# A change to a kernel

A Trainium2 kernel in raw Bass. Each change is traced through the code before it is run; then its result is given, and at the end why.

## The inputs

From the reference program:

~~~python
D_MODEL = 1024
BATCH = 1
SEQ = 512
DEPTH = 1
ATTN_HEADS = 8
HEAD_DIM = 64
ATTN_WIDTH = ATTN_HEADS * HEAD_DIM
MOBA_BLOCK = 256
MOBA_TOPK = 3
MOBA_QCHUNK = 128
REL_BUCKETS = 32
REL_MAX_DISTANCE = 2048
GMLP_WIDTH = D_MODEL // 2
GMLP_GROUPS = 8
GMLP_GROUP_DIM = GMLP_WIDTH // GMLP_GROUPS
GMLP_CHUNK = 128
PEER_HEADS = 8
PEER_NKEYS = 128
PEER_EXPERTS = PEER_NKEYS * PEER_NKEYS
PEER_QDIM = 128
PEER_HALF = PEER_QDIM // 2
PEER_TOPK = 16
PEER_TOKCHUNK = 128
IN_WIDTH = 3 * ATTN_WIDTH + 2 * GMLP_WIDTH + 2 * D_MODEL
NORM_EPS = 1e-6
NEG_INF = -1e30
kernel_name = "hybrid_moba_gmlp_peer_block"
_drawn_inputs = setup_inputs
def setup_inputs(seed: int = 0) -> dict:
    key = jax.random.key(seed)
    ks = jax.random.split(key, 24)
    f32 = jnp.float32
    L = DEPTH
    def nrm(k, shape, scale):
        return jax.random.normal(k, shape, f32) * scale
    return {
        "x": nrm(ks[0], (BATCH, SEQ, D_MODEL), 1.0),
        "c": nrm(ks[1], (BATCH, D_MODEL), 1.0),
        "ada_w": nrm(ks[2], (L, D_MODEL, 6 * D_MODEL), 0.5 * D_MODEL ** -0.5),
        "ada_b": nrm(ks[3], (L, 6 * D_MODEL), 0.02),
        "pre_g1": 1.0 + nrm(ks[4], (L, D_MODEL), 0.02),
        "post_g1": 1.0 + nrm(ks[5], (L, D_MODEL), 0.02),
        "w_in": nrm(ks[6], (L, D_MODEL, IN_WIDTH), D_MODEL ** -0.5),
        "gmlp_ln_g": 1.0 + nrm(ks[7], (L, GMLP_WIDTH), 0.02),
        "gmlp_ln_b": nrm(ks[8], (L, GMLP_WIDTH), 0.02),
        "gmlp_w_s": nrm(ks[9], (L, GMLP_GROUPS, GMLP_CHUNK, GMLP_CHUNK), GMLP_CHUNK ** -0.5),
        "gmlp_b_s": 1.0 + nrm(ks[10], (L, GMLP_GROUPS, GMLP_CHUNK), 0.02),
        "rel_bias": nrm(ks[11], (REL_BUCKETS, ATTN_HEADS), 0.5),
        "w_branch_attn": nrm(ks[12], (L, ATTN_WIDTH, D_MODEL), ATTN_WIDTH ** -0.5),
        "w_branch_gmlp": nrm(ks[13], (L, GMLP_WIDTH, D_MODEL), GMLP_WIDTH ** -0.5),
        "w_out": nrm(ks[14], (L, D_MODEL, D_MODEL), D_MODEL ** -0.5),
        "pre_g2": 1.0 + nrm(ks[15], (L, D_MODEL), 0.02),
        "post_g2": 1.0 + nrm(ks[16], (L, D_MODEL), 0.02),
        "peer_w_query": nrm(ks[17], (L, D_MODEL, PEER_HEADS * PEER_QDIM), D_MODEL ** -0.5),
        "peer_sub_keys": nrm(ks[18], (L, 2, PEER_NKEYS, PEER_HALF), PEER_HALF ** -0.5),
        "peer_u": nrm(ks[19], (L, PEER_EXPERTS, D_MODEL), D_MODEL ** -0.5),
        "peer_v": nrm(ks[20], (L, PEER_EXPERTS, D_MODEL), D_MODEL ** -0.5),
    }
def setup_inputs(seed=0):
    import zlib
    import numpy as np
    out = dict(_drawn_inputs(seed))
    spreads = {}
    factors = {'gmlp_ln_g': 3.466, 'gmlp_ln_b': 3.648, 'gmlp_b_s': 2.87, 'post_g2': 8.0}
    for name, (base, spread) in spreads.items():
        noise = np.random.default_rng([zlib.crc32(name.encode()), seed]).standard_normal(out[name].shape)
        drawn = base * np.exp(spread * noise) if base else spread * noise
        out[name] = jnp.asarray(drawn.astype(out[name].dtype))
    for name, factor in factors.items():
        out[name] = (out[name] * factor).astype(out[name].dtype)
    return out
~~~

## The kernel

This version passes the check below. Parts that the changes do not touch are left out, as marked.

~~~python
from contextlib import ExitStack
import math
import numpy as np
import concourse.bass as bass
from concourse import mybir
P = 128
D = 1024
S = 512
NT = S // P
KD = D // P
HALF = 512
H, DH = 8, 64
AW = H * DH
GW = D // 2
G, GD = 8, 64
BUCKETS, MAX_DIST = 32, 2048
PH, NK, QD = 8, 128, 128
TOPK = 16
EPS = 1e-6
NEG = -1e30
LOWEST = -3.0e38
F32 = mybir.dt.float32
F32R = mybir.dt.float32r
U32 = mybir.dt.uint32
ALU = mybir.AluOpType
ACT = mybir.ActivationFunctionType
AX = mybir.AxisListType.X
N_ADA, N_IN = 6 * D // HALF, (3 * AW + 2 * GW + 2 * D) // HALF
BLK_ADA, BLK_IN = 0, N_ADA
BLK_BRANCH = BLK_IN + N_IN
BLK_OUT = BLK_BRANCH + 2
BLK_QUERY = BLK_OUT + 2
N_BLK = BLK_QUERY
RING = 3
GRP = 4
DT = NT - 1
DS = DT * P
STEP = 4
N_STEP = NK // STEP
HEAD_TICKS = 23
def bucket_onehot():
    n = (S - 1) - np.arange(2 * S)
    exact = BUCKETS // 2
    nf = np.maximum(n, exact).astype(np.float32)
    large = exact + (np.log(nf / np.float32(exact)) / np.float32(math.log(MAX_DIST / exact))
                     * np.float32(BUCKETS - exact)).astype(np.int32)
    b = np.where(n < exact, n, np.minimum(large, BUCKETS - 1))
    hot = (np.arange(BUCKETS)[:, None] == b[None, :]) & (n >= 0)[None, :]
    return np.concatenate([hot, (n < 0)[None, :]]).astype(np.float32)
GATE_BLK = 5
def gate_jobs(a, b):
    return [("in", GATE_BLK + n // 4, n % 4) for n in range(a, b)]
def gates_before(h):
    at = 4 + 2 * h if h < 4 else 8 + h
    return gate_jobs(at, at + 1)
def gates_behind(h):
    return gate_jobs(5 + 2 * h, 6 + 2 * h) if h < 4 else []
JOBS = {}
# ... lines 59 to 78 left out
        JOBS[_n] = len(JOBS)
NORMS = [(0, t) for t in range(NT)] + [(1, 0), (1, 1), (2, 0), (2, 1), (1, 2), (1, 3), (2, 2), (2, 3)] \
    + [(3, t) for t in range(NT)]
NORM_NO = {norm: n + 1 for n, norm in enumerate(NORMS)}
def build(nc, x, c, ada_w, ada_b, rows_g, w_in, ln_gb, w_s, b_s, rel, w_branch, w_out, w_query, keys,
  u_exp, u_by_key, v_exp, hot, ident_in, anti_in, out):
    bias_dram = nc.dram_tensor("bias_scratch", [H, 2 * S], F32, kind="Internal").ap()
    ctx = ExitStack()
    with ctx:
        def sb(name, shape, dt=F32):
            return ctx.enter_context(nc.sbuf_tensor(name, shape, dt))
        def sem(name):
            return ctx.enter_context(nc.semaphore(name))
        base_byte = -(-nc.sbuf_base // 64) * 64
        def at(name, kb, shape, dt=F32):
            t = nc.alloc_sbuf_tensor_at(name, shape, dt, offset=base_byte + int(kb * 1024))
            return t[tuple(slice(None) for _ in shape)]
# ... lines 96 to 103 left out
        small = at("small", 34, [P, 256])
        ident = at("ident", 35, [P, P])
        nat = at("nat", 35.5, [P, NT, D])
        bias = at("bias", 35.5, [P, H, S])
# ... lines 108 to 113 left out
        kT = at("kT", 143.5, [P, NT, S])
# ... lines 115 to 126 left out
        acc0 = at("acc0", 28, [P, D])
        skb = at("skb", 32, [P, 2 * NK])
        junk2 = at("junk2", 87.5, [P, D])
        picks = at("picks", 91.5, [P, NT, 3, P])
        h2T = at("h2T", 119.5, [P, KD, S])
        wq = at("wq", 135.5, [P, 2, KD, HALF])
        cur = at("cur", 167.5, [P, 2, NK])
        cand = at("cand", 168.5, [P, TOPK, TOPK])
        match = at("match", 169.5, [P, 2 * TOPK, TOPK])
        spot = at("spot", 171.5, [P, 512])
# ... lines 137 to 141 left out
        best = spot[:, 96:112]
        best_i = spot[:, 112:128].bitcast(U32)
        pair_i = spot[:, 128:160].bitcast(U32).rearrange("p (a k) -> p a k", a=2)
        pair_f = spot[:, 160:192]
        iota_f = spot[:, 192:208]
        esum, einv = spot[:, 208:216], spot[:, 216:224]
        expd = spot[:, 224:352]
        shifted = spot[:, 352:480]
        split_at = 183.5
        h2_hi = at("h2_hi", split_at, [P, KD, DS], F32R)
        h2_lo = at("h2_lo", split_at + 12, [P, KD, DS], F32R)
        picksT = at("picksT", 175.5, [P, 3, DS])
        idx0 = at("idx0", 180, [P, P], U32)
        gate0 = at("gate0", 180.5, [P, P])
        hot1 = at("hot1", 163.5, [P, 2, 4, P])
        hot2 = at("hot2", 167.5, [P, 2, 4, P])
        lane_i = at("lane_i", 174.5, [P, P], mybir.dt.int32)
        lane = at("lane", 175, [P, P])
        staged = [at("staged0", 35.5, [P, NK, P]), at("staged1", 99.5, [P, NK, P])]
# ... lines 161 to 178 left out
        def mod(row):
            return gate2[:, :] if row == 5 else mods5[:, row, :]
        def cols(a, n=1):
            return small[:, a:a + n]
        sumsq, ms, rstd = (lambda k, t: cols(4 * k + t)), (lambda k, t: cols(16 + 4 * k + t)), \
            (lambda k, t: cols(32 + 4 * k + t))
        mhalf = cols(48)
        bs = cols(52, G)
        bn, mv = (lambda t: cols(60 + 6 * t, 6)), (lambda t: cols(84 + 2 * t, 2))
        v_ms, v_rstd = (lambda t: cols(92 + t)), (lambda t: cols(96 + t))
        mx, nmx, rsum, rinv = (lambda h, i: cols(100 + 4 * (h % 4) + i)), (lambda h, i: cols(116 + 4 * (h % 4) + i)), \
# ... lines 190 to 193 left out
        def prob(h, i):
            at = [0, 128, 384, 768][i]
            return probs[:, h % 2, at:at + P * (i + 1)]
        banks = [ctx.enter_context(nc.psum_tensor(f"bank{i}", [P, HALF], F32)) for i in range(8)]
        bank_full = [sem(f"bank_full{i}") for i in range(8)]
        bank_free = [sem(f"bank_free{i}") for i in range(8)]
        def bank(*job):
            return banks[JOBS[job] % 8]
        def take(eng, *job):
            eng.wait_ge(bank_full[JOBS[job] % 8], JOBS[job] // 8 + 1)
            return bank(*job)
        def free(*job):
            return bank_free[JOBS[job] % 8]
        def last_of(jobs):
            return {n % 8: n // 8 + 1 for n in sorted(JOBS[job] for job in jobs)}
        def stored(eng, *jobs):
            for b, n in last_of(jobs).items():
                eng.wait_ge(bank_free[b], n)
        def multiplied(eng, *jobs):
            for b, n in last_of(jobs).items():
                eng.wait_ge(bank_full[b], n)
        def group(kind):
            return [j for j in JOBS if j[0] == kind]
        x_in = [sem(f"x_in{t}") for t in range(NT)]
# ... lines 218 to 222 left out
        cond_exp, cond_ready, sq_ready, rstd_ready, pool_const, pool_chain, dve_chain = (
            sem(n) for n in ("cond_exp", "cond_ready", "sq_ready", "rstd_ready", "pool_const", "pool_chain",
                             "dve_chain"))
        h_ready, v_var, v_rs, v_normed, ws_masked, yg_ready, max_ready, exp_ready, p_ready = (
            sem(n) for n in ("h_ready", "v_var", "v_rs", "v_normed", "ws_masked", "yg_ready", "max_ready",
                             "exp_ready", "p_ready"))
        merged, x_new, h2_ready, idx_ready, shift_ready, soft_ready, dots_ready, gelu_ready = (
            sem(n) for n in ("merged", "x_new", "h2_ready", "idx_ready", "shift_ready", "soft_ready",
                             "dots_ready", "gelu_ready"))
        wq_in, expd_ready, h2_hi_done, h2_lo_done, picks_ready, hot_ready, hot_used, w_full, w_staged = (
            sem(n) for n in ("wq_in", "expd_ready", "h2_hi_done", "h2_lo_done", "picks_ready", "hot_ready",
                             "hot_used", "w_full", "w_staged"))
        picked, merge_read, own_gelu_done, y_taken = (
            sem(n) for n in ("picked", "merge_read", "own_gelu_done", "y_taken"))
        w_stored = [sem(f"w_stored{i}") for i in range(2)]
# ... lines 238 to 246 left out
        dve_tick, dve_passed, pool_passed = sem("dve_tick"), sem("dve_passed"), sem("pool_passed")
        w_dram = nc.dram_tensor("w_scratch", [P, NK, DS], F32, kind="Internal").ap()
        DS_GROUPS = P // 4
        v_rows_by = v_exp.rearrange("(i b) d -> b i d", b=NK)
        def turn(j, q):
            return j // STEP + 1
        class Blocks:
            def __init__(self, array, axis):
                self.array, self.axis = array, axis
            def __getitem__(self, b):
                at_b = slice(b, b + 1) if isinstance(b, int) else bass.ds(b, 1)
                if self.axis == 0:
                    return self.array[at_b].rearrange("o p n -> (o p) n")
                return self.array[:, at_b].rearrange("p o n -> p (o n)")
        u_blocks, v_blocks, w_rows = Blocks(u_by_key, 0), Blocks(v_rows_by, 0), Blocks(w_dram, 1)
        def sp_regions_free(eng):
            eng.wait_ge(w_stored[1], 16)
        def blk(n):
            return ring[:, n % RING]
# ... lines 266 to 309 left out
            def load(q, b):
                sp.dma_start(u_raw[:, q].rearrange("p k e -> p (k e)"), u_blocks[b]).then_inc(u_raw_in[q], 16)
                sp.dma_start(v_raw[:, q], v_blocks[b]).then_inc(v_raw_in[q], 16)
                sp.dma_start(w_row[:, q], w_rows[b]).then_inc(w_row_in[q], 16)
# ... lines 314 to 317 left out
            def refill(n, q):
                b = n * STEP + q
                sp.wait_ge(u_lo_done, b + 1)
                sp.wait_ge(v_lo_done, b + 1)
                sp.wait_ge(gated_done, b + 1)
                load(q, b + STEP)
# ... lines 324 to 334 left out
        def _(pool):
            chain = [0]
            def link(ins):
                chain[0] += 1
                ins.then_inc(pool_chain, 1)
                pool.wait_ge(pool_chain, chain[0])
            def norm(k, t):
                pool.wait_ge(sq_ready, NORM_NO[k, t])
                link(pool.tensor_scalar(ms(k, t), sumsq(k, t), 1.0 / D, EPS, ALU.mult, ALU.add))
                pool.tensor_tensor(rstd(k, t), ms(k, t), mhalf, ALU.pow).then_inc(rstd_ready, 1)
# ... lines 345 to 365 left out
            pool.dma_start(skb, keys).then_inc(keys_in, 16)
            for k, t in NORMS[NT:3 * NT]:
                norm(k, t)
            link(pool.iota(lane_i, pattern=[[1, P]], base=0, channel_multiplier=0))
            pool.tensor_copy(lane, lane_i).then_inc(pool_const, 1)
            def gather(table, rows, ix, signal):
                for s in range(GRP):
                    pool.indirect_dma_start(out=rows[:, s], out_offset=None, in_=table,
                                            in_offset=bass.IndirectOffsetOnAxis(ap=ix[:, s:s + 1], axis=0))\
                        .then_inc(signal, 16)
            def group_of(n):
                return idx0[:, n * GRP:(n + 1) * GRP] if isinstance(n, int) else idx0[:, bass.ds(n * GRP, GRP)]
            multiplied(pool, *group("h2T"))
            pool.wait_ge(idx_ready, 1)
            sp_regions_free(pool)
            pool.tensor_copy(idx_u, group_of(0)).then_inc(idx_u_set, 1)
# ... lines 382 to 386 left out
            def next_rows(n):
                pool.wait_ge(u_rows_used, n + 1)
                pool.nop().then_inc(pool_passed, 1)
                pool.tensor_copy(idx_u, group_of(n + 1)).then_inc(idx_u_set, 1)
                pool.wait_ge(idx_u_set, n + 2)
                pool.nop().then_inc(pool_passed, 1)
                gather(u_exp, u_rows, idx_u, u_rows_in)
                pool.wait_ge(v_rows_used, n + 1)
                pool.nop().then_inc(pool_passed, 1)
                pool.tensor_copy(idx_v, group_of(n + 1)).then_inc(idx_v_set, 1)
                pool.wait_ge(idx_v_set, n + 2)
                pool.nop().then_inc(pool_passed, 1)
                gather(v_exp, v_rows, idx_v, v_rows_in)
            with pool.Fori(0, N_STEP - 1) as n:
# ... lines 401 to 404 left out
        def _(pe):
            def start(*job):
                if JOBS[job] >= 8:
                    pe.wait_ge(free(*job), JOBS[job] // 8)
                return bank(*job)
            def full(last, *job):
                last.then_inc(bank_full[JOBS[job] % 8], 1)
            def arrived(n):
                pe.wait_ge(blk_in[n % RING], 16 * (n // RING + 1))
                return blk(n)
            def product(job, pairs):
                o = start(*job)
                for k, (a, b) in enumerate(pairs):
                    last = pe.matmul(o[:, :], a, b, start=(k == 0), stop=(k == len(pairs) - 1))
                full(last, *job)
            def transposes(job, blocks):
                o = start(*job)
                for k, a in enumerate(blocks):
                    last = pe.transpose(o[:, k * P:(k + 1) * P], a, ident[:, :])
                full(last, *job)
# ... lines 425 to 444 left out
            def project(*jobs):
                for _, b, j in jobs:
                    w = arrived(BLK_IN + b)
                    cut = slice(j * P, (j + 1) * P)
                    product(("in", b, j), [(w[:, k, cut], hT[:, k, :]) if b < 2 else (hT[:, k, cut], w[:, k, :])
                                           for k in range(KD)])
            def logits(h):
                r0 = DH * (h % 2)
                for i in range(NT):
                    o = start("s", h, i)
                    w = P * (i + 1)
                    full(pe.matmul(o[:, 0:w], qT[r0:r0 + DH, h // 2, i * P:(i + 1) * P],
                                   kT[r0:r0 + DH, h // 2, 0:w], start=True, stop=True), "s", h, i)
# ... lines 458 to 501 left out
            def mixer_out(t):
                stored(pe, ("mT", t, 0), ("mT", t, 1))
                for f in range(2):
                    product(("y", t, f), [(mT[:, k, t * P:(t + 1) * P], wo[f][:, k, :]) for k in range(KD)])
            mixer_out(0)
            mixer_out(1)
            pe.wait_ge(wq_in, 32)
            pe.wait_ge(keys_in, 16)
            for t in range(NT):
                cut = slice(t * P, (t + 1) * P)
                pe.wait_ge(h2_ready, t + 1)
                for f in range(2):
                    rows = h2_0 if t == 0 else h2[:, t]
# ... lines 515 to 529 left out
                    full(last, "sc", t, q)
                if t + 2 < NT:
                    mixer_out(t + 2)
            for t in range(1, NT):
                pe.wait_ge(picks_ready, t + 1)
                transposes(("kT", t), [picks[:, t, a, :] for a in range(3)])
            stored(pe, *[j for j in JOBS if JOBS[j] >= len(JOBS) - 8])
            def spread(g, r):
                pe.wait_ge(hot_ready, g + 1)
                if isinstance(g, int):
                    if g >= 2:
                        pe.wait_ge(w_staged, g - 1)
                else:
                    pe.wait_ge(w_staged, g - 1)
                for j in range(4):
                    last = pe.matmul(banks[6 + r][:, j * P:(j + 1) * P], hot1[:, r, j], hot2[:, r, j],
                                     start=True, stop=True)
                last.then_inc(w_full, 1)
            for g in range(2):
                spread(g, g)
            with pe.Fori(1, DT * DS_GROUPS // 2) as m:
                for r in range(2):
                    spread(m * 2 + r, r)
            def first(j, r):
                pe.wait_ge(u_lo_done, j + 1)
                if not isinstance(j, int) or j >= 2:
                    pe.wait_ge(gel_done, j - 1)
                o = banks[6 + r][:, 0:DS]
                for k in range(KD):
                    pe.matmul(o, u_hi[:, r, k], h2_hi[:, k], start=(k == 0), stop=False)
                    pe.matmul(o, u_hi[:, r, k], h2_lo[:, k], start=False, stop=False)
                    last = pe.matmul(o, u_lo[:, r, k], h2_hi[:, k], start=False, stop=(k == KD - 1))
                last.then_inc(a_full, 1)
            def second(j, r):
                pe.wait_ge(v_lo_done, j + 1)
                pe.wait_ge(g_lo_done, j + 1)
                is_first, is_last = (isinstance(j, int) and j == n for n in (0, NK - 1))
                for t in range(DT):
                    cut = slice(t * P, (t + 1) * P)
                    for f in range(2):
                        o, half = banks[2 * t + f][:, :], slice(f * HALF, (f + 1) * HALF)
                        pe.matmul(o, g_hi[:, r, cut], v_hi[:, r, half], start=is_first, stop=False)
                        pe.matmul(o, g_hi[:, r, cut], v_lo[:, r, half], start=False, stop=False)
                        last = pe.matmul(o, g_lo[:, r, cut], v_hi[:, r, half], start=False, stop=is_last)
                last.then_inc(v_done, 1)
            pe.wait_ge(w_staged, DT * DS_GROUPS)
            pe.wait_ge(h2_lo_done, 1)
            first(0, 0)
            for q in range(STEP):
# ... lines 579 to 589 left out
        def _(act):
            def quads(a, t, f):
                return a[:, 4 * f:4 * f + 4, t * P:(t + 1) * P]
            def four(o):
                return o[:, :].rearrange("p (k t) -> p k t", k=4)
            def squares(k, t, a, spare):
                if NT * k + t:
                    act.wait_ge(sq_ready, NT * k + t)
                act.activation(spare, a, ACT.Square, accum_out=sumsq(k, t)).then_inc(sq_ready, 1)
# ... lines 599 to 626 left out
            def gates(jobs):
                for _, b, j in jobs:
                    o = take(act, "in", b, j)
                    gate, f = (ga, b - 5) if b < 7 else (gg, b - 7)
                    act.activation(gate[:, j, f * HALF:(f + 1) * HALF], o[:, :], ACT.Tanh, scale=0.5)\
                        .then_inc(free("in", b, j), 1)
            def soft(h):
                for i in range(NT):
                    act.wait_ge(max_ready, NT * h + i + 1)
                    act.activation(prob(h, i), prob(h, i), ACT.Exp, bias=nmx(h, i), accum_out=rsum(h, i))\
                        .then_inc(exp_ready, 1)
# ... lines 638 to 644 left out
            for h in range(H):
# ... lines 646 to 658 left out
                o = take(act, "pv", h)
                act.activation(yaT[r0:r0 + DH, h // 2, :], o[r0:r0 + DH, :], ACT.Copy).then_inc(free("pv", h), 1)
            for t in range(NT):
                for f in range(2):
                    if (t, f) == (0, 0):
                        multiplied(act, ("pv", H - 1))
                    o = take(act, "mT", t, f)
                    act.activation(quads(mT, t, f), four(o), ACT.Copy, scale=0.5).then_inc(free("mT", t, f), 1)
            def mixer_out(t):
                for f in range(2):
                    o = take(act, "y", t, f)
                    act.activation(nat[:, t, f * HALF:(f + 1) * HALF], o[:, :], ACT.Copy)\
                        .then_inc(free("y", t, f), 1)
                stored(act, ("y", t, 0), ("y", t, 1))
            sq = [NT]
            def squares_of(k, t, a, spare):
                act.wait_ge(sq_ready, sq[0])
                act.activation(spare, a, ACT.Square, accum_out=sumsq(k, t)).then_inc(sq_ready, 1)
                sq[0] += 1
            def x_squares(t):
                act.wait_ge(x_new, t + 1)
                squares_of(2, t, xr[:, t, :], junk2)
            act.wait_ge(p_ready, NT * H)
# ... lines 682 to 688 left out
            for t in range(NT):
                for f in range(2):
                    o = take(act, "h2T", t, f)
                    act.activation(quads(h2T, t, f), four(o), ACT.Copy).then_inc(free("h2T", t, f), 1)
                if t:
                    multiplied(act, *[("sc", t - 1, q) for q in range(4)])
                for f in range(2):
                    o = take(act, "pq", t, f)
                    act.activation(pqT[:, 4 * f:4 * f + 4, :], four(o), ACT.Copy).then_inc(free("pq", t, f), 1)
                if t >= 2:
                    act.wait_ge(picked, t - 1)
                else:
                    act.wait_ge(merge_read, 1)
                for q in range(4):
                    o = take(act, "sc", t, q)
                    act.activation(scores[:, t % 2, 2 * q:2 * q + 2, :], o[:, :].rearrange("p (e k) -> p e k", e=2),
                                   ACT.Copy).then_inc(free("sc", t, q), 1)
                if t + 2 < NT:
                    mixer_out(t + 2)
                    squares_of(1, t + 2, nat[:, t + 2, :], junk2)
                if t:
                    act.wait_ge(picked, t)
                    act.activation(expd, shifted, ACT.Exp).then_inc(expd_ready, 1)
                if 2 <= t + 1 < NT:
                    x_squares(t + 1)
            act.wait_ge(picked, NT)
            act.activation(expd, shifted, ACT.Exp).then_inc(expd_ready, 1)
            act.wait_ge(picks_ready, NT)
            act.activation(h2_hi, h2T[:, :, P:S], ACT.Copy).then_inc(h2_hi_done, 1)
            for t in range(1, NT):
                o = take(act, "kT", t)
                act.activation(picksT[:, :, (t - 1) * P:t * P], o[:, 0:3 * P].rearrange("p (a t) -> p a t", a=3),
                               ACT.Copy).then_inc(free("kT", t), 1)
            def stage(g, r, t, at_token):
                act.wait_ge(w_full, g + 1)
                o = banks[6 + r][:, :].rearrange("p (t b) -> p b t", t=4)
                tokens = slice(at_token, at_token + 4) if isinstance(at_token, int) else bass.ds(at_token, 4)
                act.activation(staged[t % 2][:, :, tokens], o, ACT.Copy).then_inc(w_staged, 1)
            for t in range(DT):
                if t == 0:
                    multiplied(act, *group("kT"))
                if t == 1:
                    act.wait_ge(h2_lo_done, 1)
                if t == 2:
                    act.wait_ge(w_stored[0], 16)
                with act.Fori(0, DS_GROUPS // 2) as m:
                    for r in range(2):
                        stage(m * 2 + (t * DS_GROUPS + r), r, t, m * 8 + 4 * r)
            def u_high(j, q):
                r = q % 2
                act.wait_ge(u_raw_in[q], 16 * turn(j, q))
                if not isinstance(j, int) or j >= 2:
                    act.wait_ge(a_full, j - 1)
                act.activation(u_hi[:, r], u_raw[:, q], ACT.Copy).then_inc(u_hi_done, 1)
            def v_high(j, q):
                r = q % 2
                act.wait_ge(v_raw_in[q], 16 * turn(j, q))
                if not isinstance(j, int) or j >= 2:
                    act.wait_ge(v_done, j - 1)
                act.activation(v_hi[:, r], v_raw[:, q], ACT.Copy).then_inc(v_hi_done, 1)
            def block_step(b, q):
                r = q % 2
                act.wait_ge(a_full, b + 1)
                if not isinstance(b, int) or b >= 2:
                    act.wait_ge(gated_done, b - 1)
                act.activation(gel[:, r], banks[6 + r][:, 0:DS], ACT.Gelu_apprx_tanh).then_inc(gel_done, 1)
                if not isinstance(b, int) or b + 2 < NK:
                    u_high(b + 2, (q + 2) % STEP)
                act.wait_ge(gated_done, b + 1)
                if not isinstance(b, int) or b >= 2:
                    act.wait_ge(v_done, b - 1)
                act.activation(g_hi[:, r], gated[:, r], ACT.Copy).then_inc(g_hi_done, 1)
                if not isinstance(b, int) or b + 1 < NK:
                    v_high(b + 1, (q + 1) % STEP)
            def own_gelu(n):
                act.wait_ge(u_rows_used, n + 1)
                act.activation(dots_gelu, dots, ACT.Gelu_apprx_tanh).then_inc(own_gelu_done, 1)
# ... lines 766 to 792 left out
        def _(dve):
            chain = [0]
            def link(ins):
                chain[0] += 1
                ins.then_inc(dve_chain, 1)
                dve.wait_ge(dve_chain, chain[0])
# ... lines 799 to 846 left out
            def biased(h):
                if h >= 2:
                    multiplied(dve, *[("pT", h - 2, i) for i in range(NT)])
                for i in range(NT):
                    o = take(dve, "s", h, i)
                    w = P * (i + 1)
                    link(dve.tensor_tensor_reduce(out=prob(h, i), in0=o[:, 0:w], in1=bias[:, h, S - w:S], scale=1.0,
                                                  scalar=LOWEST, op0=ALU.add, op1=ALU.max, accum_out=mx(h, i)))
                    dve.nop().then_inc(free("s", h, i), 1)
                    dve.tensor_scalar(nmx(h, i), mx(h, i), -1.0, None, ALU.mult).then_inc(max_ready, 1)
            def normed(h):
                for i in range(NT):
                    dve.wait_ge(exp_ready, NT * h + i + 1)
                    link(dve.reciprocal(rinv(h, i), rsum(h, i)))
                    dve.tensor_scalar(prob(h, i), prob(h, i), rinv(h, i), None, ALU.mult).then_inc(p_ready, 1)
# ... lines 862 to 880 left out
            def x_step(t):
                dve.wait_ge(rstd_ready, NORM_NO[1, t])
                dve.wait_ge(x_in[t], 32)
                link(dve.scalar_tensor_tensor(nat[:, t, :], nat[:, t, :], rstd(1, t), mod(2), ALU.mult, ALU.mult))
                dve.tensor_tensor(xr[:, t, :], xr[:, t, :], nat[:, t, :], ALU.add).then_inc(x_new, 1)
            def h2_step(t):
                rows = h2_0 if t == 0 else h2[:, t]
                dve.wait_ge(rstd_ready, NORM_NO[2, t])
                link(dve.scalar_tensor_tensor(rows, xr[:, t, :], rstd(2, t), mod(4), ALU.mult, ALU.mult))
                dve.tensor_tensor(rows, rows, mod(3), ALU.add).then_inc(h2_ready, 1)
            base, ticks = [0], [0]
            def tick(ins):
                ticks[0] += 1
                ins.then_inc(dve_tick, 1)
                return ticks[0]
            def after(n):
                dve.wait_ge(dve_tick, base[0] + n)
            def after_apart(n):
                dve.wait_ge(dve_tick, base[0] + n)
                dve.nop().then_inc(dve_passed, 1)
            def top_two_sides(t, h):
# ... lines 902 to 927 left out
                m = tick(dve.max(best[:, 8:16], flat(cand)))
                after_apart(m)
                m = tick(dve.max_index(best_i[:, 8:16], best[:, 8:16], flat(cand)))
                tick(dve.tensor_scalar(shifted[:, places], best, best[:, 0:1], None, ALU.subtract))
                after(m)
                tick(dve.tensor_single_scalar(pair_i[:, 0, :], best_i, 4, ALU.logical_shift_right))
                m = tick(dve.tensor_single_scalar(pair_i[:, 1, :], best_i, 15, ALU.bitwise_and))
# ... lines 935 to 942 left out
                    m = tick(dve.tensor_tensor(m4[:, a], m4[:, a],
                                               top_f[:, a, :].unsqueeze(1).to_broadcast([P, TOPK, TOPK]), ALU.mult))
                after(m)
                tick(dve.tensor_reduce(picks[:, t, 0:2, places], m4, AX, ALU.add))
            def flat(a):
                return a.rearrange("p a b -> p (a b)")
            def pick(t):
                stored(dve, *[("sc", t, q) for q in range(4)])
                start = base[0] + ticks[0]
                with dve.Fori(0, PH) as h:
                    base[0], ticks[0] = h * HEAD_TICKS + start, 0
                    top_two_sides(t, h)
                    assert ticks[0] == HEAD_TICKS, ticks[0]
                base[0], ticks[0] = start + PH * HEAD_TICKS, 0
                after(0)
                dve.nop().then_inc(picked, 1)
                dve.wait_ge(expd_ready, t + 1)
                heads = expd.rearrange("p (h k) -> p h k", h=PH)
                after(tick(dve.tensor_reduce(esum, heads, AX, ALU.add)))
                after(tick(dve.reciprocal(einv, esum)))
                dve.tensor_tensor(picks[:, t, 2, :].rearrange("p (h k) -> p h k", h=PH), heads,
                                  einv.unsqueeze(2).to_broadcast([P, PH, TOPK]), ALU.mult).then_inc(picks_ready, 1)
            x_step(0)
            x_step(1)
            h2_step(0)
            h2_step(1)
            multiplied(dve, *group("mT"))
            dve.wait_ge(h2_ready, 2)
            link(dve.tensor_copy(iota_f, iota_i))
            link(dve.memset(acc0, 0.0))
            pick(0)
            for t in range(2, NT):
                x_step(t)
                h2_step(t)
                pick(t - 1)
            pick(NT - 1)
            dve.wait_ge(picks_ready, NT)
            multiplied(dve, *group("h2T"))
            dve.scalar_tensor_tensor(idx0, picks[:, 0, 0, :], float(NK), picks[:, 0, 1, :], ALU.mult, ALU.add)\
                .then_inc(idx_ready, 1)
            dve.tensor_copy(gate0, picks[:, 0, 2, :]).then_inc(idx_ready, 1)
            dve.wait_ge(idx_ready, 2)
            dve.wait_ge(h2_hi_done, 1)
            dve.tensor_tensor(h2_lo, h2T[:, :, P:S], h2_hi.bitcast(F32), ALU.subtract).then_inc(h2_lo_done, 1)
            stored(dve, *group("kT"))
            multiplied(dve, *group("pq"))
            dve.wait_ge(pool_const, 1)
            def hots(g, r, token):
                if not isinstance(g, int) or g >= 2:
                    dve.wait_ge(w_full, g - 1)
                four = slice(token, token + 4) if isinstance(token, int) else bass.ds(token, 4)
                dve.tensor_tensor(hot1[:, r], lane.unsqueeze(1).to_broadcast([P, 4, P]),
                                  picksT[:, 0, four].unsqueeze(2).to_broadcast([P, 4, P]), ALU.is_equal)
                for j in range(4):
                    at_t = slice(token + j, token + j + 1) if isinstance(token, int) else bass.ds(token + j, 1)
                    ins = dve.tensor_scalar(hot2[:, r, j], lane, picksT[:, 1, at_t], picksT[:, 2, at_t],
                                            ALU.is_equal, ALU.mult)
                ins.then_inc(hot_ready, 1)
            for g in range(2):
                hots(g, g, 4 * g)
            with dve.Fori(1, DT * DS_GROUPS // 2) as m:
                for r in range(2):
                    hots(m * 2 + r, r, m * 8 + 4 * r)
            def u_low(j, q):
                r = q % 2
                dve.wait_ge(u_hi_done, j + 1)
                dve.tensor_tensor(u_lo[:, r], u_raw[:, q], u_hi[:, r].bitcast(F32), ALU.subtract)\
                    .then_inc(u_lo_done, 1)
            def v_low(j, q):
                r = q % 2
                dve.wait_ge(v_hi_done, j + 1)
                dve.tensor_tensor(v_lo[:, r], v_raw[:, q], v_hi[:, r].bitcast(F32), ALU.subtract)\
                    .then_inc(v_lo_done, 1)
            def block_step(b, q):
                r = q % 2
                dve.wait_ge(gel_done, b + 1)
                dve.wait_ge(w_row_in[q], 16 * turn(b, q))
                dve.tensor_tensor(gated[:, r], gel[:, r], w_row[:, q], ALU.mult).then_inc(gated_done, 1)
                if not isinstance(b, int) or b + 2 < NK:
                    u_low(b + 2, (q + 2) % STEP)
                dve.wait_ge(g_hi_done, b + 1)
                dve.tensor_tensor(g_lo[:, r], gated[:, r], g_hi[:, r].bitcast(F32), ALU.subtract)\
                    .then_inc(g_lo_done, 1)
                if not isinstance(b, int) or b + 1 < NK:
                    v_low(b + 1, (q + 1) % STEP)
# ... lines 1028 to 1069 left out
def kernel(x, c, ada_w, ada_b, pre_g1, post_g1, w_in, gmlp_ln_g, gmlp_ln_b, gmlp_w_s, gmlp_b_s, rel_bias,
# ... lines 1071 to 1092 left out
    args = [nc.dram_tensor(k, list(v.shape), F32, kind="ExternalInput").ap() for k, v in arrays.items()]
    out = nc.dram_tensor("out", [1, S, D], F32, kind="ExternalOutput").ap()
# ... lines 1095 to 1097 left out
~~~

## The check

Each version is built for the chip and then run in the instruction-level simulator with its race detector on. The run must end, and the outputs must be finite and agree with the reference within bounds. A version can fail by a data race, a semaphore race, a deadlock, NaN or inf, wrong values, a read of memory that it has not written, or a refusal by the build. The simulator fills memory that was never written with NaN and refuses most reads of bytes that still belong to an earlier tile.

## Change 1, to the kernel above

~~~diff
--- before.py
+++ after.py
@@ -38,6 +38,7 @@
 STEP = 4
 N_STEP = NK // STEP
 HEAD_TICKS = 23
+POOL_ROWS = 3
 def bucket_onehot():
     n = (S - 1) - np.arange(2 * S)
     exact = BUCKETS // 2
@@ -127,7 +128,7 @@
         acc0 = at("acc0", 28, [P, D])
         skb = at("skb", 32, [P, 2 * NK])
         junk2 = at("junk2", 87.5, [P, D])
-        picks = at("picks", 91.5, [P, NT, 3, P])
+        picks = [at(f"picks{t}", kb, [P, 3, P]) for t, kb in enumerate((175.5, 99.5, 101, 177))]
         h2T = at("h2T", 119.5, [P, KD, S])
         wq = at("wq", 135.5, [P, 2, KD, HALF])
         cur = at("cur", 167.5, [P, 2, NK])
@@ -145,16 +146,17 @@
         pair_f = spot[:, 160:192]
         iota_f = spot[:, 192:208]
         esum, einv = spot[:, 208:216], spot[:, 216:224]
-        expd = spot[:, 224:352]
-        shifted = spot[:, 352:480]
+        expd = [spot[:, 224 + P * r:352 + P * r] for r in range(2)]
+        shifted = at("shifted", 173.5, [P, 2, P])
         split_at = 183.5
         h2_hi = at("h2_hi", split_at, [P, KD, DS], F32R)
         h2_lo = at("h2_lo", split_at + 12, [P, KD, DS], F32R)
-        picksT = at("picksT", 175.5, [P, 3, DS])
-        idx0 = at("idx0", 180, [P, P], U32)
-        gate0 = at("gate0", 180.5, [P, P])
+        picksT = at("picksT", 178.5, [P, 3, DS])
+        idx0 = at("idx0", 183, [P, P], U32)
+        gate0 = picks[0][:, 2, :]
         hot1 = at("hot1", 163.5, [P, 2, 4, P])
-        hot2 = at("hot2", 167.5, [P, 2, 4, P])
+        apart = at("apart", 32, [P, 4, P])
+        hot2 = at("hot2", 24, [P, 2, 4, P])
         lane_i = at("lane_i", 174.5, [P, P], mybir.dt.int32)
         lane = at("lane", 175, [P, P])
         staged = [at("staged0", 35.5, [P, NK, P]), at("staged1", 99.5, [P, NK, P])]
@@ -183,6 +185,8 @@
         sumsq, ms, rstd = (lambda k, t: cols(4 * k + t)), (lambda k, t: cols(16 + 4 * k + t)), \
             (lambda k, t: cols(32 + 4 * k + t))
         mhalf = cols(48)
+        one = cols(49)
+        four_picks = small[:, 216:224].rearrange("p (a j) -> p a j", a=2)
         bs = cols(52, G)
         bn, mv = (lambda t: cols(60 + 6 * t, 6)), (lambda t: cols(84 + 2 * t, 2))
         v_ms, v_rstd = (lambda t: cols(92 + t)), (lambda t: cols(96 + t))
@@ -226,12 +230,11 @@
         h_ready, v_var, v_rs, v_normed, ws_masked, yg_ready, max_ready, exp_ready, p_ready = (
             sem(n) for n in ("h_ready", "v_var", "v_rs", "v_normed", "ws_masked", "yg_ready", "max_ready",
                              "exp_ready", "p_ready"))
-        merged, x_new, h2_ready, idx_ready, shift_ready, soft_ready, dots_ready, gelu_ready = (
-            sem(n) for n in ("merged", "x_new", "h2_ready", "idx_ready", "shift_ready", "soft_ready",
-                             "dots_ready", "gelu_ready"))
-        wq_in, expd_ready, h2_hi_done, h2_lo_done, picks_ready, hot_ready, hot_used, w_full, w_staged = (
-            sem(n) for n in ("wq_in", "expd_ready", "h2_hi_done", "h2_lo_done", "picks_ready", "hot_ready",
-                             "hot_used", "w_full", "w_staged"))
+        merged, x_new, h2_ready, idx_ready = (sem(n) for n in ("merged", "x_new", "h2_ready", "idx_ready"))
+        wq_in, expd_ready, h2_hi_done, h2_lo_done, picks_ready, hot1_act, hot2_pool, hots_dve, apart_done = (
+            sem(n) for n in ("wq_in", "expd_ready", "h2_hi_done", "h2_lo_done", "picks_ready", "hot1_act",
+                             "hot2_pool", "hots_dve", "apart_done"))
+        w_full, w_staged, picks_copied = sem("w_full"), sem("w_staged"), sem("picks_copied")
         picked, merge_read, own_gelu_done, y_taken = (
             sem(n) for n in ("picked", "merge_read", "own_gelu_done", "y_taken"))
         w_stored = [sem(f"w_stored{i}") for i in range(2)]
@@ -366,6 +369,7 @@
             pool.dma_start(skb, keys).then_inc(keys_in, 16)
             for k, t in NORMS[NT:3 * NT]:
                 norm(k, t)
+            pool.memset(one, 1.0).then_inc(pool_const, 1)
             link(pool.iota(lane_i, pattern=[[1, P]], base=0, channel_multiplier=0))
             pool.tensor_copy(lane, lane_i).then_inc(pool_const, 1)
             def gather(table, rows, ix, signal):
@@ -375,6 +379,28 @@
                         .then_inc(signal, 16)
             def group_of(n):
                 return idx0[:, n * GRP:(n + 1) * GRP] if isinstance(n, int) else idx0[:, bass.ds(n * GRP, GRP)]
+            def gate_rows(n, g, r, token, some):
+                if not isinstance(g, int) or g >= 2:
+                    pool.wait_ge(w_full, g - 1)
+                    pool.nop().then_inc(pool_passed, 1)
+                four = slice(token, token + 4) if isinstance(token, int) else bass.ds(token, 4)
+                pool.tensor_copy(four_picks, picksT[:, 1:3, four]).then_inc(picks_copied, 1)
+                pool.wait_ge(picks_copied, n + 1)
+                pool.nop().then_inc(pool_passed, 1)
+                for j in some:
+                    ins = pool.tensor_scalar(hot2[:, r, j], lane, four_picks[:, 0, j:j + 1], four_picks[:, 1, j:j + 1],
+                                             ALU.is_equal, ALU.mult)
+                ins.then_inc(hot2_pool, 1)
+            pool.wait_ge(pool_const, 2)
+            stored(pool, ("kT", 1))
+            for g in range(2):
+                gate_rows(g, g, g, 4 * g, range(4))
+            with pool.Fori(1, DS_GROUPS // 2) as m:
+                for r in range(2):
+                    gate_rows(m * 2 + r, m * 2 + r, r, m * 8 + 4 * r, range(4))
+            stored(pool, ("kT", 2), ("kT", 3))
+            with pool.Fori(DS_GROUPS // 2, DT * DS_GROUPS // 2) as m:
+                gate_rows(m + DS_GROUPS // 2, m * 2 + 1, 1, m * 8 + 4, range(4 - POOL_ROWS, 4))
             multiplied(pool, *group("h2T"))
             pool.wait_ge(idx_ready, 1)
             sp_regions_free(pool)
@@ -530,12 +556,19 @@
                     full(last, "sc", t, q)
                 if t + 2 < NT:
                     mixer_out(t + 2)
-            for t in range(1, NT):
+            def picks_across(t):
                 pe.wait_ge(picks_ready, t + 1)
-                transposes(("kT", t), [picks[:, t, a, :] for a in range(3)])
-            stored(pe, *[j for j in JOBS if JOBS[j] >= len(JOBS) - 8])
-            def spread(g, r):
-                pe.wait_ge(hot_ready, g + 1)
+                transposes(("kT", t), [picks[t][:, a, :] for a in range(3)])
+            picks_across(1)
+            stored(pe, *[j for j in JOBS if JOBS[j] >= JOBS["kT", 1] - 7 and j not in (("kT", 2), ("kT", 3))])
+            def spread(g, r, pair):
+                if pair is None:
+                    pe.wait_ge(hot1_act, g + 1)
+                    pe.wait_ge(hot2_pool, g + 1)
+                else:
+                    pe.wait_ge(hots_dve, g - (DS_GROUPS - 1))
+                    if r == 1:
+                        pe.wait_ge(hot2_pool, pair + (DS_GROUPS // 2 + 1))
                 if isinstance(g, int):
                     if g >= 2:
                         pe.wait_ge(w_staged, g - 1)
@@ -546,10 +579,17 @@
                                      start=True, stop=True)
                 last.then_inc(w_full, 1)
             for g in range(2):
-                spread(g, g)
-            with pe.Fori(1, DT * DS_GROUPS // 2) as m:
+                spread(g, g, None)
+            with pe.Fori(1, DS_GROUPS // 2) as m:
                 for r in range(2):
-                    spread(m * 2 + r, r)
+                    spread(m * 2 + r, r, None)
+            pe.wait_ge(w_staged, DS_GROUPS)
+            picks_across(2)
+            picks_across(3)
+            stored(pe, ("kT", 2), ("kT", 3))
+            with pe.Fori(DS_GROUPS // 2, DT * DS_GROUPS // 2) as m:
+                for r in range(2):
+                    spread(m * 2 + r, r, m)
             def first(j, r):
                 pe.wait_ge(u_lo_done, j + 1)
                 if not isinstance(j, int) or j >= 2:
@@ -675,6 +715,11 @@
                 act.wait_ge(sq_ready, sq[0])
                 act.activation(spare, a, ACT.Square, accum_out=sumsq(k, t)).then_inc(sq_ready, 1)
                 sq[0] += 1
+            def gates_exp(t):
+                act.wait_ge(picked, t + 1)
+                if t >= 2:
+                    act.wait_ge(picks_ready, t - 1)
+                act.activation(expd[t % 2], shifted[:, t % 2], ACT.Exp).then_inc(expd_ready, 1)
             def x_squares(t):
                 act.wait_ge(x_new, t + 1)
                 squares_of(2, t, xr[:, t, :], junk2)
@@ -706,16 +751,11 @@
                 if t + 2 < NT:
                     mixer_out(t + 2)
                     squares_of(1, t + 2, nat[:, t + 2, :], junk2)
-                if t:
-                    act.wait_ge(picked, t)
-                    act.activation(expd, shifted, ACT.Exp).then_inc(expd_ready, 1)
+                if t in (1, 2):
+                    gates_exp(t - 1)
                 if 2 <= t + 1 < NT:
                     x_squares(t + 1)
-            act.wait_ge(picked, NT)
-            act.activation(expd, shifted, ACT.Exp).then_inc(expd_ready, 1)
-            act.wait_ge(picks_ready, NT)
-            act.activation(h2_hi, h2T[:, :, P:S], ACT.Copy).then_inc(h2_hi_done, 1)
-            for t in range(1, NT):
+            def picks_across(t):
                 o = take(act, "kT", t)
                 act.activation(picksT[:, :, (t - 1) * P:t * P], o[:, 0:3 * P].rearrange("p (a t) -> p a t", a=3),
                                ACT.Copy).then_inc(free("kT", t), 1)
@@ -724,16 +764,50 @@
                 o = banks[6 + r][:, :].rearrange("p (t b) -> p b t", t=4)
                 tokens = slice(at_token, at_token + 4) if isinstance(at_token, int) else bass.ds(at_token, 4)
                 act.activation(staged[t % 2][:, :, tokens], o, ACT.Copy).then_inc(w_staged, 1)
-            for t in range(DT):
-                if t == 0:
-                    multiplied(act, *group("kT"))
-                if t == 1:
-                    act.wait_ge(h2_lo_done, 1)
-                if t == 2:
-                    act.wait_ge(w_stored[0], 16)
-                with act.Fori(0, DS_GROUPS // 2) as m:
+            def stages(t, lo, hi):
+                with act.Fori(lo, hi) as m:
                     for r in range(2):
                         stage(m * 2 + (t * DS_GROUPS + r), r, t, m * 8 + 4 * r)
+            def first_hots(g, r, token):
+                if not isinstance(g, int) or g >= 2:
+                    act.wait_ge(w_full, g - 1)
+                if not isinstance(g, int) or g >= 1:
+                    act.wait_ge(hot1_act, g)
+                for j in range(4):
+                    at_t = slice(token + j, token + j + 1) if isinstance(token, int) else bass.ds(token + j, 1)
+                    ins = act.activation(apart[:, j], lane, ACT.Abs, bias=picksT[:, 0, at_t], scale=-1.0)
+                ins.then_inc(apart_done, 1)
+                act.wait_ge(apart_done, g + 1)
+                act.activation(hot1[:, r], apart, ACT.Relu, bias=one, scale=-1.0).then_inc(hot1_act, 1)
+            def hots_and_stages(lo, hi):
+                with act.Fori(lo, hi) as m:
+                    for r in range(2):
+                        stage(m * 2 + (r - 2), r, 0, m * 8 + (4 * r - 8))
+                        first_hots(m * 2 + r, r, m * 8 + 4 * r)
+            picks_across(1)
+            act.wait_ge(h2_ready, NT)
+            act.wait_ge(sq_ready, sq[0])
+            multiplied(act, *group("y"))
+            act.wait_ge(pool_const, 2)
+            multiplied(act, *group("sc"))
+            stored(act, ("kT", 1))
+            first_hots(0, 0, 0)
+            first_hots(1, 1, 4)
+            hots_and_stages(1, DS_GROUPS // 4)
+            gates_exp(2)
+            multiplied(act, *group("h2T"))
+            act.activation(h2_hi, h2T[:, :, P:S], ACT.Copy).then_inc(h2_hi_done, 1)
+            hots_and_stages(DS_GROUPS // 4, DS_GROUPS // 2)
+            for r in range(2):
+                stage(DS_GROUPS - 2 + r, r, 0, P - 8 + 4 * r)
+            gates_exp(3)
+            picks_across(2)
+            picks_across(3)
+            act.wait_ge(h2_lo_done, 1)
+            multiplied(act, ("kT", 2), *group("pq"))
+            stages(1, 0, DS_GROUPS // 2)
+            act.wait_ge(w_stored[0], 16)
+            stages(2, 0, DS_GROUPS // 2)
             def u_high(j, q):
                 r = q % 2
                 act.wait_ge(u_raw_in[q], 16 * turn(j, q))
@@ -928,7 +1002,7 @@
                 m = tick(dve.max(best[:, 8:16], flat(cand)))
                 after_apart(m)
                 m = tick(dve.max_index(best_i[:, 8:16], best[:, 8:16], flat(cand)))
-                tick(dve.tensor_scalar(shifted[:, places], best, best[:, 0:1], None, ALU.subtract))
+                tick(dve.tensor_scalar(shifted[:, t % 2, places], best, best[:, 0:1], None, ALU.subtract))
                 after(m)
                 tick(dve.tensor_single_scalar(pair_i[:, 0, :], best_i, 4, ALU.logical_shift_right))
                 m = tick(dve.tensor_single_scalar(pair_i[:, 1, :], best_i, 15, ALU.bitwise_and))
@@ -943,7 +1017,7 @@
                     m = tick(dve.tensor_tensor(m4[:, a], m4[:, a],
                                                top_f[:, a, :].unsqueeze(1).to_broadcast([P, TOPK, TOPK]), ALU.mult))
                 after(m)
-                tick(dve.tensor_reduce(picks[:, t, 0:2, places], m4, AX, ALU.add))
+                tick(dve.tensor_reduce(picks[t][:, 0:2, places], m4, AX, ALU.add))
             def flat(a):
                 return a.rearrange("p a b -> p (a b)")
             def pick(t):
@@ -956,11 +1030,12 @@
                 base[0], ticks[0] = start + PH * HEAD_TICKS, 0
                 after(0)
                 dve.nop().then_inc(picked, 1)
+            def divide(t):
                 dve.wait_ge(expd_ready, t + 1)
-                heads = expd.rearrange("p (h k) -> p h k", h=PH)
+                heads = expd[t % 2].rearrange("p (h k) -> p h k", h=PH)
                 after(tick(dve.tensor_reduce(esum, heads, AX, ALU.add)))
                 after(tick(dve.reciprocal(einv, esum)))
-                dve.tensor_tensor(picks[:, t, 2, :].rearrange("p (h k) -> p h k", h=PH), heads,
+                dve.tensor_tensor(picks[t][:, 2, :].rearrange("p (h k) -> p h k", h=PH), heads,
                                   einv.unsqueeze(2).to_broadcast([P, PH, TOPK]), ALU.mult).then_inc(picks_ready, 1)
             x_step(0)
             x_step(1)
@@ -971,38 +1046,34 @@
             link(dve.tensor_copy(iota_f, iota_i))
             link(dve.memset(acc0, 0.0))
             pick(0)
+            divide(0)
             for t in range(2, NT):
                 x_step(t)
                 h2_step(t)
                 pick(t - 1)
+                if t == 2:
+                    divide(1)
             pick(NT - 1)
-            dve.wait_ge(picks_ready, NT)
-            multiplied(dve, *group("h2T"))
-            dve.scalar_tensor_tensor(idx0, picks[:, 0, 0, :], float(NK), picks[:, 0, 1, :], ALU.mult, ALU.add)\
-                .then_inc(idx_ready, 1)
-            dve.tensor_copy(gate0, picks[:, 0, 2, :]).then_inc(idx_ready, 1)
-            dve.wait_ge(idx_ready, 2)
+            divide(2)
             dve.wait_ge(h2_hi_done, 1)
             dve.tensor_tensor(h2_lo, h2T[:, :, P:S], h2_hi.bitcast(F32), ALU.subtract).then_inc(h2_lo_done, 1)
-            stored(dve, *group("kT"))
-            multiplied(dve, *group("pq"))
-            dve.wait_ge(pool_const, 1)
-            def hots(g, r, token):
-                if not isinstance(g, int) or g >= 2:
-                    dve.wait_ge(w_full, g - 1)
-                four = slice(token, token + 4) if isinstance(token, int) else bass.ds(token, 4)
-                dve.tensor_tensor(hot1[:, r], lane.unsqueeze(1).to_broadcast([P, 4, P]),
-                                  picksT[:, 0, four].unsqueeze(2).to_broadcast([P, 4, P]), ALU.is_equal)
-                for j in range(4):
-                    at_t = slice(token + j, token + j + 1) if isinstance(token, int) else bass.ds(token + j, 1)
-                    ins = dve.tensor_scalar(hot2[:, r, j], lane, picksT[:, 1, at_t], picksT[:, 2, at_t],
-                                            ALU.is_equal, ALU.mult)
-                ins.then_inc(hot_ready, 1)
-            for g in range(2):
-                hots(g, g, 4 * g)
-            with dve.Fori(1, DT * DS_GROUPS // 2) as m:
+            divide(3)
+            dve.wait_ge(picks_ready, NT)
+            dve.scalar_tensor_tensor(idx0, picks[0][:, 0, :], float(NK), picks[0][:, 1, :], ALU.mult, ALU.add)\
+                .then_inc(idx_ready, 1)
+            stored(dve, ("kT", 2), ("kT", 3))
+            dve.wait_ge(pool_const, 2)
+            with dve.Fori(DS_GROUPS // 2, DT * DS_GROUPS // 2) as m:
                 for r in range(2):
-                    hots(m * 2 + r, r, m * 8 + 4 * r)
+                    dve.wait_ge(w_full, m * 2 + (r - 1))
+                    dve.tensor_tensor(hot1[:, r], lane.unsqueeze(1).to_broadcast([P, 4, P]),
+                                      picksT[:, 0, bass.ds(m * 8 + 4 * r, 4)].unsqueeze(2).to_broadcast([P, 4, P]),
+                                      ALU.is_equal)
+                    for j in range(4 if r == 0 else 4 - POOL_ROWS):
+                        token = bass.ds(m * 8 + (4 * r + j), 1)
+                        ins = dve.tensor_scalar(hot2[:, r, j], lane, picksT[:, 1, token], picksT[:, 2, token],
+                                                ALU.is_equal, ALU.mult)
+                    ins.then_inc(hots_dve, 1)
             def u_low(j, q):
                 r = q % 2
                 dve.wait_ge(u_hi_done, j + 1)
~~~

### Trace

1. The diff, hunk by hunk.
- `POOL_ROWS = 3` is added.
- `picks` becomes four [P,3,P] tensors at KiB 175.5, 99.5, 101 and 177.
- `expd` becomes two slices of `spot`, and `shifted` moves to 173.5.
- `picksT` moves to 178.5 and `idx0` to 183. `gate0` aliases `picks[0]`, `hot2` moves to 24, and `apart` is new at 32.
- `one` and `four_picks` are new columns of `small`.
- Semaphores `hot1_act`, `hot2_pool`, `hots_dve`, `apart_done` and `picks_copied` appear; `hot_ready` and others go.
- Pool gains `gate_rows`; PE splits `picks_across` and `spread`.
- ACT gains `gates_exp`, `first_hots` and interleaved stages.
- DVE splits `divide` from `pick`, drops several waits, and builds hots only for groups 32 to 95.

2. Do the new addresses collide among themselves?
- Each `picks[t]` is 3*128*4 = 1536 B: 175.5–177, 99.5–101, 101–102.5 and 177–178.5.
- `picksT` is 3*384*4 = 4608 B: 178.5–183. `idx0` is 183–183.5, then `h2_hi` starts.
- `spot` is 171.5–173.5, `shifted` 173.5–174.5, `lane_i` to 175, `lane` to 175.5.
- `hot2` is 24–28, beside `acc0` at 28–32. `apart` is 32–34, over `skb` (32–33) and below `small` at 34.
- Among the tensors listed here no pair overlaps except `apart` over `skb`. ACT runs `multiplied(act, *group("sc"))` before writing `apart`, so the last score matmuls are complete.
- Owners of 24–28 and of the later block buffers are in left-out lines and are not guessed.

3. `hot1` (163.5–167.5) covers the tail of `wq` (135.5–167.5). Can ACT write it while PE reads `wq`? The `sc` wait comes after the `pq` matmuls in PE order, and matmuls complete in program order by the Trainium skill's TensorE page. That closes it.

4. Pool writes `hot2` with no `h2_ready` wait of its own. It waits `stored(pool, ("kT", 1))`. PE issues kT1 after its whole t loop, which includes `h2_ready` 4, and ACT has drained it. Thus all `h2_step` reads are complete before Pool reaches the new region.

5. `shifted` and `expd` parity.
- `pick(2)` rewrites `shifted[0]`. `divide(0)` had waited `expd_ready` 1, so ACT had read it.
- `pick(3)` rewrites `shifted[1]` after `divide(1)` waited `expd_ready` 2.
- `gates_exp(2)` rewrites `expd[0]` after `picks_ready` 1; `gates_exp(3)` rewrites `expd[1]` after 2.
- Each half has its guard.

6. Does splitting `divide` deadlock?
- DVE at t=2 runs `pick(1)`, then waits `expd_ready` 2. ACT at t=2 runs `gates_exp(1)` before `x_squares(3)`, which needs `x_new` 4 from later DVE work, so the order fits.
- `divide(2)` waits `expd_ready` 3, given by `gates_exp(2)` between the two `hots_and_stages` calls. Those loops need only PE, Pool and ACT.
- `h2_hi` follows at once. DVE then makes `h2_lo` and waits `expd_ready` 4; ACT reaches `gates_exp(3)` after stage 31 without needing DVE beyond `picked` 4. No cycle is formed.

7. PE and the banks.
- The `stored` list before spreading takes jobs from seven before kT1, without kT2 and kT3. If the three kT jobs are consecutive, this covers all eight residues.
- `picks_across(2)` and `(3)` come after `w_staged` 32, so banks 6 and 7 have no pending stage. `stored(pe, ("kT", 2), ("kT", 3))` precedes the third loop. No printed bank conflict remains.

8. Group counts, phase one.
- g=0 and g=1 wait `hot1_act` and `hot2_pool` at 1 and 2.
- ACT at m=1: `stage(0)`, tokens 0–3, then `first_hots(2)` after `w_full` 1 and `hot1_act` 2; then `stage(1)` and `first_hots(3)`.
- At m=8, groups 14 and 15 are staged and 16 and 17 built. At m=15, 28 and 29 are staged and 30 and 31 built.
- The tail stages 30 and 31 at tokens 120 and 124. `w_staged` reaches 32.

9. Phase two, 32 to 95.
- At m=16, DVE waits `w_full` 31 for group 32, so group 30 has been multiplied. PE waits `hots_dve` 1.
- For group 33, Pool has n=32, waits `w_full` 32 and writes rows 1–3. DVE writes row 0. PE waits `hots_dve` 2 and `hot2_pool` 33, which is the 32 of phase one plus one.
- A middle trip, m=30: group 61 waits `hots_dve` 30 and `hot2_pool` 47; Pool's n is 46.
- The last, m=47: 64 on both semaphores. The counts agree.

10. Is `four_picks` overwritten while still read?
- Read after write is held by `pool.wait_ge(picks_copied, n + 1)`.
- In phase one, group g's copy waits only `w_full` g-1, which proves g-2 done. The `tensor_scalar`s of g-1 precede the copy on Pool with no semaphore wait between.
- Each core serves the same 16 partitions and starts N+1 only once its share of N is finished, by the Trainium skill's GPSIMD page. Both operands use all partitions in place, so the old read comes first on every core.
- Physically it is ordered. ACT does take an explicit wait for the like case on `apart` (`act.wait_ge(hot1_act, g)`), so this is where a strict detector could object.

11. Values. ACT computes |pick - lane|, then relu(1 - that): 1 at equality, 0 at any other integer. `apart` is read after `apart_done` g+1. `one` and `lane` are covered by `pool_const` 2, whose two increments are both needed. Pool's two pointer scalars share fp32, and `four_picks` [P,2,4] matches the source shape. No GpSimd operand is in PSUM.

12. `staged0` (35.5–99.5) is now written while `pick(2)` or `pick(3)` may run. The old `picks` there has moved out. `nat` and `junk2` are covered by `h2_ready` NT and the `sq_ready` wait. The place of `scores` is left out.
`staged1` covers `picks[1]`, `picks[2]`, `h2T` and `wq`. ACT waits kT2 and kT3 full, `h2_lo_done` and `pq`, which closes it.

13. Removed waits. `multiplied(dve, *group("h2T"))` is gone, but DVE waits `h2_hi_done`, and ACT waited h2T before that. `idx_ready` now gets one increment; Pool waits 1. A hidden wait for 2 is not shown. `gate0` is complete by `picks_ready` NT. It must survive at 176.5–177 until the own tokens are done; its later neighbours are partly left out (own).

14. Weighing. Counts, parities and banks close. The riskiest new access is Pool's phase-one rewrite of `four_picks`, held by in-order work on each core after `pool.wait_ge(w_full, g - 1)`. Hidden placements leave some doubt about a race or an overwrite. The forecast is a pass.

Verdict before the run: it passes the check (chance of passing: 73 in 100).

### Result

The version failed with a data race.

~~~text
RaceCondition: Single-core race (core 0)
WRITE(small_57) without proper synchronization with prior op READ(small_57) which is Pool instruction #51, but this WRITE is only synchronized with Pool instructions through #50.
Prior Instruction I-456 :  PL TensorScalarPtr out=[dt.float32@hot2_101_set:[[1024, 128], [1, 128]]] in=[dt.float32@lane_103_set:[[128, 128], [1, 128]], dt.float32@small_57_set+216:[[256, 128], [1, 1]], dt.float32@small_57_set+220:[[256, 128], [1, 1]]] op0=AluOpType.is_equal reverse0=False op1=AluOpType.mult reverse1=False apply_transpose=False is_tensor_scalar_addr=False is_scalar_tensor_tensor=False is_tensor_tensor_scan=False negate_second_output=False 
Current Instruction I-460 :  PL TensorCopy out=[dt.float32@small_57_set+216:[[256, 128], [1, 8]]] in=[dt.float32@picksT_97_set+388:[[1152, 128], [384, 2], [1, 4]]]  update:S[picks_copied]++1
~~~

## Why change 1 failed

Another version passed the same check. Against the failing version:

~~~diff
--- before.py
+++ after.py
@@ -383,6 +383,9 @@
                 if not isinstance(g, int) or g >= 2:
                     pool.wait_ge(w_full, g - 1)
                     pool.nop().then_inc(pool_passed, 1)
+                if not isinstance(n, int) or n:
+                    pool.wait_ge(hot2_pool, n)
+                    pool.nop().then_inc(pool_passed, 1)
                 four = slice(token, token + 4) if isinstance(token, int) else bass.ds(token, 4)
                 pool.tensor_copy(four_picks, picksT[:, 1:3, four]).then_inc(picks_copied, 1)
                 pool.wait_ge(picks_copied, n + 1)
~~~

The message's write, I-460, is Pool's `pool.tensor_copy(four_picks, picksT[:, 1:3, four])`. Its source offset 388 is row 1 (384) plus token 4, so this is group 1. The read, I-456, takes `small` columns 216 and 220 into the start of `hot2`, so it is the j=0 `tensor_scalar` of group 0.

For g=1, `if not isinstance(g, int) or g >= 2:` skips the `w_full` wait. Pool's last wait is `pool.wait_ge(picks_copied, n + 1)` in group 0. It covers the copy before I-456, which fits "through #50". The copy for group 1 then overwrites scalars that #51 reads, with no wait between. In the first-phase loop, `w_full` g-1 proves only group g-2, so group g-1's reads are likewise unordered. Phase two is covered: the preceding Pool group there is g-2.

The deciding rule behind the message: a later Pool write over bytes that an earlier Pool instruction reads needs a wait that covers that read, or an explicit drain.

The repair's `pool.wait_ge(hot2_pool, n)` waits for the last `tensor_scalar` of the previous call, and n=0 has nothing to wait for. It gives the checker a real completion edge.

A chip is likely unharmed (not run). All operands start at partition 0, and the Trainium skill's GPSIMD page says a core starts instruction N+1 once its share of N is finished, so each core reads its scalars before overwriting them. The message is stricter than that page.

On a chip. Only the checker objects to this; by the code and the pages no harm to the result on a chip follows (not run).

The trace in hindsight. Step 10 reached the exact buffer and instructions, then dismissed them. It wrote that "the `tensor_scalar`s of g-1 precede the copy on Pool with no semaphore wait between" and that "a strict detector could object", but let "Physically it is ordered." decide. The check asked about is the race detector, so per-core order on the chip did not decide it.

The kernel shows the convention: Pool's own `link` waits after an instruction before a dependent one, and ACT's `act.wait_ge(hot1_act, g)` guards the same kind of rewrite, of `apart`.

Step 10 also said that in phase one the copy "waits only `w_full` g-1". For g=0 and g=1 it waits on no `w_full` at all, which is where the failure came. Step 14 repeated the mistake by naming `pool.wait_ge(w_full, g - 1)` as part of the guard. The counts in steps 8 and 9 recompute correctly.

To carry over. When a change adds a small single-buffered scratch on Pool that each call rewrites, check that a semaphore wait covers the previous call's reads, starting with the calls whose cross-engine wait is skipped. Queue order between two Pool compute instructions, even where it is safe on the chip, does not satisfy this race detector.
